# A change to a kernel

A Trainium2 kernel in Tile. Each change is traced through the code before it is run; then its result is given, and at the end why.

## The inputs

From the reference program:

~~~python
D_MODEL = 1024
BATCH = 1
SEQ = 512
DEPTH = 1
CHUNK = 64
S5_WIDTH = 512
S5_GROUP = 16
S5_GROUPS = S5_WIDTH // S5_GROUP
S5_STATE = 64
DT_MIN = 1e-3
DT_MAX = 1e-1
MLA_HEADS = 8
QK_NOPE = 64
QK_ROPE = 32
V_HEAD = 64
Q_LORA = 384
KV_LORA = 256
ROPE_THETA = 10000.0
Q_BLOCK = 128
SGU_WIDTH = 512
SGU_GROUPS = 4
SGU_CHUNK = 128
N_BRANCH = 3
BRANCH_WIDTH = 512
FF_HIDDEN = -(-8 * D_MODEL // (3 * 256)) * 256
DEEPNORM_ALPHA = (2 * DEPTH) ** 0.25
DEEPNORM_BETA = (8 * DEPTH) ** -0.25
LN_EPS = 1e-5
RMS_EPS = 1e-6
NEG_INF = -1e30
IN_WIDTHS = (S5_WIDTH, Q_LORA, KV_LORA, QK_ROPE, SGU_WIDTH, SGU_WIDTH, N_BRANCH * D_MODEL)
IN_OFFSETS = tuple(int(o) for o in np.cumsum(IN_WIDTHS)[:-1])
IN_WIDTH = sum(IN_WIDTHS)
_first_inputs = first_inputs
_narrow_inputs = first_inputs
DEPTH_2 = 2
N_MIXERS = 2
N_ATTN_LAYERS = (DEPTH_2 + 1) // 2
N_MLSTM_LAYERS = DEPTH_2 // 2
DIL_CONFIGS = ((128, 1), (512, 4), (2048, 16))
N_GROUPS = len(DIL_CONFIGS)
ATTN_HEADS = 8
def setup_inputs(seed=0):
    out = dict(first_inputs(seed))
    for name, value in second_inputs(seed + 1).items():
        if name != "x":
            out[name + "_2"] = value
    return out
def setup_inputs(seed=0):
    import zlib
    import numpy as np
    out = dict(_drawn_inputs(seed))
    spreads = {}
    factors = {'s5_b_glu': 8.0,
     'attn_norm_2': 8.0,
     'attn_w_in_2': 8.0,
     'attn_w_out_2': 8.0,
     'mlstm_norm_2': 64.0,
     'mlstm_w_in_2': 64.0,
     'mlstm_conv_w_2': 200.0,
     'mlstm_conv_b_2': 200.0,
     'mlstm_ig_bias_2': 200.0,
     'mlstm_fg_bias_2': 200.0,
     'mlstm_head_gain_2': 200.0,
     'mlstm_w_out_2': 64.0,
     'ffn_norm_2': 8.0,
     'ffn_w_in_2': 8.0,
     'ffn_w_out_2': 8.0}
    for name, (base, spread) in spreads.items():
        noise = np.random.default_rng([zlib.crc32(name.encode()), seed]).standard_normal(out[name].shape)
        drawn = base * np.exp(spread * noise) if base else spread * noise
        out[name] = jnp.asarray(drawn.astype(out[name].dtype))
    for name, factor in factors.items():
        out[name] = (out[name] * factor).astype(out[name].dtype)
    return out
~~~

## The kernel

This version passes the check below. Parts that the changes do not touch are left out, as marked.

~~~python
import math
import numpy as np
import concourse.bass as bass
import concourse.tile as tile
from concourse import mybir
from concourse.masks import make_identity
F32 = mybir.dt.float32
F32R = mybir.dt.float32r
I32 = mybir.dt.int32
AF = mybir.ActivationFunctionType
ALU = mybir.AluOpType
AX = mybir.AxisListType
P = 128
T = 512
NT = 4
D = 1024
KD = 8
FFH = 2816
NEG = -1e30
# ... lines 20 to 33 left out
class Bg:
    def __init__(self, gen, rate=1.0, delay=0.0):
        self.gen = gen
        self.delay = delay
        self.every = 1.0 / rate
        self.at = None
        self.done = False
    def one(self):
        if not self.done:
            try:
                return next(self.gen)
            except StopIteration:
                self.done = True
    def steps(self, now):
        if self.at is None:
            self.at = now + self.delay
        n = 0
        while not self.done and self.at <= now:
            n += 1
            self.at += self.every
        return n
    def hold(self, now, lag):
        if lag:
            self.at = max(self.at, now + lag)
    def finish(self):
        while not self.done:
            self.one()
# ... lines 61 to 98 left out
class Core:
# ... lines 100 to 110 left out
        self.pend = []
        self.bgs = []
# ... lines 113 to 118 left out
    def nm(self, s):
        self.n += 1
        return f"{s}_{self.n}"
    def page(self, shape=None, dt=F32, name="pg"):
        return self.pg.tile(list(shape or [P, 1024]), dt, tag="pg", name=self.nm(name))
    def split_page(self, name="hl", w=512):
        return self.page([P, 2, w], F32R, name)
    def xtile(self, name="xT"):
        return self.xp.tile([P, 4, 2, T], F32R, tag="xT", name=self.nm(name))
    def t2(self, w=512, dt=F32, name="t2"):
        return self.tp.tile([P, 520], dt, tag="t2", name=self.nm(name))[:, :w]
    def small(self, shape, dt=F32, name="s", tag=None, bufs=None):
        return self.sm.tile(list(shape), dt, tag=tag or name, name=self.nm(name), bufs=bufs)
    def ps(self, name="ps"):
        return self.pp.tile([P, 512], F32, tag="ps", name=self.nm(name), bufs=8)
    def split(self, hi, lo, src, hi_eng="act", lo_eng="dve", half=False, later=None):
        nc = self.nc
        if half:
            nc.scalar.activation(hi, src, AF.Copy, scale=0.5)
            nc.vector.scalar_tensor_tensor(lo, src, 0.5, hi.bitcast(F32), op0=ALU.mult, op1=ALU.subtract)
            return
        if hi_eng == "act":
            nc.scalar.copy(hi, src)
        elif hi_eng == "dve":
            nc.vector.tensor_copy(hi, src)
        else:
            nc.gpsimd.tensor_copy(hi, src)
        eng = nc.vector if lo_eng == "dve" else nc.gpsimd
        f = lambda: eng.tensor_tensor(lo, src, hi.bitcast(F32), op=ALU.subtract)
        if later is None:
            f()
        else:
            later.append(f)
# ... lines 152 to 160 left out
    def prefetch(self, n_raw, n_split):
        nc = self.nc
        n_raw, n_split = min(n_raw, len(self.specs)), min(n_split, len(self.specs))
        while self.i_split < n_split or self.i_raw < n_raw:
            if self.i_raw < n_raw and self.i_raw - self.i_split < self.RAW:
                srcs, kt, n, _ = self.specs[self.i_raw]
# ... lines 167 to 209 left out
        self.pend = list(evacs)
# ... lines 211 to 216 left out
        self.bgs = [b for b in self.bgs if not b.done]
    def flush(self):
        for f in self.pend:
            f()
        self.pend = []
    def linear_fm(self, lin, xT, evac):
# ... lines 223 to 240 left out
        if self.left:
# ... lines 242 to 244 left out
            for gi in range(first):
                ents = lin.groups[gi]
                ps = [self.ps("fm") for _ in ents]
                for ci, (k0, kk) in enumerate(ch):
                    hl = self.slab(lin, idx)
# ... lines 250 to 266 left out
        for gi in range(first, len(lin.groups)):
            ents = lin.groups[gi]
            ps = [self.ps("fm") for _ in ents]
            for ci, (k0, kk) in enumerate(ch):
                hl = self.slab(lin, idx)
# ... lines 272 to 281 left out
    def linear_tm(self, lin, xT, evac, tail=2, post=None):
        idx = 0
        for gi, ents in enumerate(lin.groups):
            n = sum(e[1] for e in ents)
            ps = [self.ps("tm") for _ in range(NT)]
# ... lines 287 to 334 left out
        self.bgs = [b for b in self.bgs if not b.done]
    def drain(self, *bgs):
# ... lines 337 to 339 left out
        self.bgs = [b for b in self.bgs if not b.done]
    def rsqrt(self, ms, shape, eng=None):
        eng = eng or self.nc.vector
        p, n = shape
        it = self.small([P, n], I32, "rq_i", tag=f"rq_i{n}", bufs=2)[:p]
        y = self.small([P, n], F32, "rq_y", tag=f"rq_y{n}", bufs=4)[:p]
        t = self.small([P, n], F32, "rq_t", tag=f"rq_t{n}", bufs=2)[:p]
        self.nc.vector.tensor_scalar(it, ms.bitcast(I32), 1, None, op0=ALU.logical_shift_right)
        self.nc.vector.tensor_scalar(it, it, -1, 0x5F3759DF, op0=ALU.mult, op1=ALU.add)
        cur = it.bitcast(F32)
        for _ in range(3):
            if n == 1 and eng is self.nc.vector:
                eng.scalar_tensor_tensor(t, cur, ms, cur, op0=ALU.mult, op1=ALU.mult)
            else:
                eng.tensor_tensor(t, cur, cur, op=ALU.mult)
                eng.tensor_tensor(t, t, ms, op=ALU.mult)
            eng.tensor_scalar(t, t, -0.5, 1.5, op0=ALU.mult, op1=ALU.add)
            eng.tensor_tensor(y, cur, t, op=ALU.mult)
            cur = y
        return y
    def rms_scale(self, src, width, junk):
        nc = self.nc
        ss = self.small([P, 1], F32, "ss", bufs=4)
        nc.scalar.activation(junk, src, AF.Square, accum_out=ss)
        ms = self.small([P, 1], F32, "ms", bufs=4)
        nc.vector.tensor_scalar(ms, ss, 1.0 / width, 1e-6, op0=ALU.mult, op1=ALU.add)
        return self.rsqrt(ms, (P, 1))
    def ln_stats(self, src, width):
        nc = self.nc
        nchunk = width // 512
        st = self.small([P, nchunk, 6], F32, "bst", tag=f"bst{nchunk}", bufs=4)
        for c in range(nchunk):
            nc.vector.bn_stats(st[:, c, :], src[:, c * 512 : (c + 1) * 512])
        mv = self.small([P, 2], F32, "bmv", bufs=4)
        nc.vector.bn_aggr(mv, st)
        ve = self.small([P, 1], F32, "bve", bufs=4)
        nc.vector.tensor_scalar(ve, mv[:, 1:2], 1e-5, None, op0=ALU.add)
        return mv[:, 0:1], self.rsqrt(ve, (P, 1))
    def reduce_angle(self, ang, p0, p1, n):
        nc = self.nc
        sl = slice(p0, p1)
# ... lines 381 to 383 left out
        nc.vector.tensor_scalar(k[sl, :n], k[sl, :n], MAGIC, None, op0=ALU.subtract)
# ... lines 385 to 392 left out
    def sincos(self, r, p0, p1, n, sin_out, cos_out):
        nc = self.nc
        sl = slice(p0, p1)
# ... lines 396 to 403 left out
    def bcast_row(self, row, width, name="bc", page=None):
        pg = page if page is not None else self.page(name=name)
# ... lines 406 to 410 left out
    def fm_pe(self, src, nk=KD):
# ... lines 412 to 418 left out
    def fm_split(self, pss, tiles, t, order="same", hi_eng="act"):
        for ps, x in zip(pss, tiles):
            src = ps.rearrange("p (k q) -> p k q", k=4)
            if order == "same":
                dst = [x[:, :, c, t * P : (t + 1) * P] for c in range(2)]
            elif order == "r2n":
                dst = [x[:, :, c, :].rearrange("p k (l r) -> p k l r", r=4)[:, :, :, t] for c in range(2)]
            else:
                src = ps.rearrange("p (k l r) -> p k l r", k=4, r=4)
                dst = [
                    x[:, :, c, :].rearrange("p k (r l) -> p k l r", r=4)[:, :, 32 * t : 32 * t + 32, :] for c in range(2)
                ]
            self.split(dst[0], dst[1], src, hi_eng=hi_eng)
# ... lines 432 to 443 left out
    def run(self):
# ... lines 445 to 451 left out
        ) as self.xp, tc.tile_pool(name="pg", bufs=self.NPG) as self.pg:
            with tc.manual_schedule():
                self.consts()
                self.plan_all()
                h, xT = self.block1()
                self.block2(h, xT)
    def plan_all(self):
        ins = self.ins
        L = {}
        def pair(c0, n):
            return [[(c0 + 256 * g, P), (c0 + 256 * g + P, P)] for g in range(n)]
        def fm(name, w, K, groups, kt=4, k0=0, rot=0):
            L[name] = self.plan(Lin(w, K, groups, "fm", kt, k0, rot))
        def tm(name, w, K, groups, kt=2, k0=0):
            L[name] = self.plan(Lin(w, K, groups, "tm", kt, k0))
        halves = [[(0, 512)], [(512, 512)]]
        nh = FFH // P // 2
        def ffn(name, w_in, w_out):
            for part in range(2):
                j0 = part * nh
                fm(f"{name}i{part}", w_in, D, [[((j0 + j) * P, P), (FFH + (j0 + j) * P, P)] for j in range(nh)])
                tm(f"{name}o{part}", w_out, nh * P, halves, 2, j0)
        w = ins["w_in"][0]
        tm("sgv", w, D, [[(1696, 512)]])
        fm("sgu", w, D, pair(1184, 2))
        fm("u5", w, D, pair(0, 2))
        tm("cq", w, D, [[(512, 384)]])
        tm("ckv", w, D, [[(896, 288)]])
        fm("gates", w, D, pair(2208, 12))
        fm("br2", ins["w_branch"][0, 2], 512, pair(0, 4))
        fm("glu", ins["s5_w_glu"][0], 512, pair(0, 2))
        fm("br0", ins["w_branch"][0, 0], 512, pair(0, 4))
        fm("br1", ins["w_branch"][0, 1], 512, pair(0, 4))
        tm("wo", ins["w_out"][0], D, halves)
        ffn("f1", ins["ffn_w_in"][0], ins["ffn_w_out"][0])
        w = ins["attn_w_in_2"][0]
        def head(hd):
            fm(f"qk{hd}", w, D, [[(g * 3072 + hd * P, P), (g * 3072 + 1024 + hd * P, P)] for g in range(3)], rot=32)
            tm(f"v{hd}", w, D, [[(g * 3072 + 2048 + hd * P, P) for g in range(3)]])
        self.attn_order = [0, 1, 2, 3, "a0:3", 4, 5, 6, 7, "a3:8"]
        for e in self.attn_order:
            if isinstance(e, int):
                head(e)
            else:
                h0, h1 = (int(x) for x in e[1:].split(":"))
# ... lines 497 to 504 stand in the diff
        self.L = L
    def resid(self, lin, xT, h, gain, first, post=None, stats=None, tail=2):
        nc = self.nc
        def ev(gi, t, ps):
            cs = slice(gi * 512, gi * 512 + 512)
            dst = h[t][:, cs]
            if gain is None:
                nc.vector.tensor_tensor(dst, ps, dst, op=ALU.add)
            else:
                s = self.t2(name="rs")
                nc.vector.tensor_tensor(s, ps, gain[:, cs], op=ALU.mult)
                if first:
                    nc.vector.scalar_tensor_tensor(dst, dst, f32(ALPHA), s, op0=ALU.mult, op1=ALU.add)
                else:
                    nc.vector.tensor_tensor(dst, dst, s, op=ALU.add)
            if stats:
                stats(t, gi)
        self.linear_tm(lin, xT, ev, tail, post)
    def swiglu(self, name, xT, h, gain, first, post=None, stats=None):
        nc = self.nc
        for part in range(2):
            hid = []
            def ev(gi, ps):
# ... lines 528 to 531 left out
                self.split(pg[:, 0, :], pg[:, 1, :], s)
                hid.append(pg)
            self.linear_fm(self.L[f"{name}i{part}"], xT, ev)
            self.flush()
            last = part == 1
            self.resid(
                self.L[f"{name}o{part}"], hid, h, gain, first and part == 0, post if last else None, stats if last else None
            )
            self.flush()
    def rms_post(self, h, gain_row, name, order="same", fp32_out=None):
        nc = self.nc
        g = self.bcast_row(gain_row, D, name + "g")
        ss = self.small([P, NT, 2], name="rss", bufs=2)
# ... lines 545 to 547 left out
        def stats(t, half):
            j = self.t2(name="junk")
            nc.scalar.activation(j, h[t][:, half * 512 : half * 512 + 512], AF.Square, accum_out=ss[:, t, half : half + 1])
        def el1(t):
            ms = self.small([P, 1], name="ms", bufs=4)
            nc.vector.tensor_tensor(ms, ss[:, t, 0:1], ss[:, t, 1:2], op=ALU.add)
            nc.vector.tensor_scalar(ms, ms, 1.0 / D, 1e-6, op0=ALU.mult, op1=ALU.add)
            r = self.rsqrt(ms, (P, 1))
            xn[t] = self.page(name="xn")
            for c in range(2):
                cs = slice(c * 512, c * 512 + 512)
                nc.vector.scalar_tensor_tensor(xn[t][:, cs], h[t][:, cs], r, g[:, cs], op0=ALU.mult, op1=ALU.mult)
        def pe(t):
            if not xts:
                xts.extend(self.xtile() for _ in range(2))
            pss[t] = self.fm_pe(xn[t])
        def el2(t):
            self.fm_split(pss.pop(t), xts, t, order)
        return stats, (el1, pe, el2), xts
class Block1(Core):
# ... lines 568 to 574 left out
        ps = self.ps("ct")
# ... lines 576 to 578 left out
    def first_input(self):
# ... lines 580 to 593 left out
        for k in range(KD):
# ... lines 595 to 603 left out
        xp = [self.page([P, 2, 512], name="xf") for _ in range(4)]
        xf = [xp[k // 2][:, k % 2, :] for k in range(KD)]
        for k in range(KD):
# ... lines 607 to 609 left out
            nc.scalar.copy(xf[k], ps)
        self.prefetch(self.RAW, 0)
        for k in range(KD):
# ... lines 613 to 619 left out
        ps = self.ps("adac")
        for j in range(2):
            for b in range(KD):
# ... lines 623 to 629 left out
        xts = [self.xtile("hT") for _ in range(2)]
        def scaled(k):
            if k < KD:
# ... lines 633 to 636 left out
        for k in range(KD):
            scaled(k + 1)
            self.split(xts[k // 4][:, k % 4, 0, :], xts[k // 4][:, k % 4, 1, :], xf[k])
        for _ in vec_cols:
            pass
        return xts
    def ada_gen(self, j, plus_one, dst, ahead=2, dma=None, eng=None):
# ... lines 644 to 651 left out
        def load(k):
            if k < KD:
# ... lines 654 to 731 left out
        for i, dst in enumerate((sc, sh)):
            nc.sync.dma_start(dst[0].rearrange("(b p) -> b p", p=P), z[:, i, :])
        yield
    def vec_cols(self):
        nc = self.nc
        rows = self.small([40, P], name="vrows", bufs=1)
# ... lines 738 to 744 left out
        ps = self.ps("vc")
# ... lines 746 to 835 left out
        ps = self.ps("s5t")
# ... lines 837 to 910 left out
    def s5_main(self, uf):
# ... lines 912 to 916 left out
        def rows(i):
# ... lines 918 to 1018 left out
        ps = self.ps("sgut")
# ... lines 1020 to 1025 left out
    def sgu_gen(self, sv, su):
        nc = self.nc
        gb = self.page(name="sgb")
# ... lines 1029 to 1034 left out
        mv = self.small([P, NT, 2], name="sgmv", bufs=1)
        yield
        for t in range(NT):
            st = self.small([P, 6], name="sgst", bufs=2)
# ... lines 1039 to 1042 left out
        rs = self.rsqrt(ve, (P, NT))
# ... lines 1044 to 1088 left out
    def rope_fm(self, dst, src, tab, p0, pool=True):
# ... lines 1090 to 1097 left out
        eng.tensor_tensor(dst, t[sl], sh[sl], op=ALU.add)
# ... lines 1099 to 1131 left out
        ps = self.ps("kpeT")
# ... lines 1133 to 1139 left out
    def mla_gen(self, prep, res):
# ... lines 1141 to 1181 left out
            ps = self.ps("mv")
# ... lines 1183 to 1195 left out
        qts, kf, ups, ss_, sm_, pr_, pt_, pts_, ops_ = {}, {}, {}, {}, {}, {}, {}, {}, {}
# ... lines 1197 to 1233 left out
        def s_el(i):
            h, t = divmod(i, 4)
            n = P * (t + 1)
            ss = ss_.pop(i)
# ... lines 1238 to 1245 left out
        def s_exp(i):
            h, t = divmod(i, 4)
            ss, mx = sm_[i]
            dn = sm_[i] = self.small([P, 1], name="mdn", bufs=4)
# ... lines 1250 to 1289 left out
        def o_el(h):
# ... lines 1291 to 1293 left out
            rs = slice(64 * (h % 2), 64 * (h % 2) + 64)
# ... lines 1295 to 1340 left out
        for i, pg in enumerate(res):
            self.dump(f"ymlah{i}", pg[:, 0, :].bitcast(F32))
            self.dump(f"ymlal{i}", pg[:, 1, :].bitcast(F32))
    def block1(self):
        nc = self.nc
        ins = self.ins
        L = self.L
# ... lines 1348 to 1429 left out
        def branch(b, y, first, last):
# ... lines 1431 to 1437 left out
            def ev(gi, ps):
                for mi in range(2):
# ... lines 1440 to 1446 left out
                    if last:
                        pg = self.split_page("mT")
                        d, s = "p (r l) -> p r l", "p (l r) -> p r l"
                        self.split(
# ... lines 1451 to 1455 left out
                load(2 * gi + 2)
                load(2 * gi + 3)
            self.linear_fm(L[f"br{b}"], y, ev)
            self.flush()
        self.grain = 2
        yt = self.xtile("yT")
        for q in range(4):
            self.split(yt[:, q, 0, :], yt[:, q, 1, :], su[q])
# ... lines 1464 to 1467 left out
        for q in range(4):
            nc.scalar.activation(uf[q], uf[q], AF.Gelu_apprx_tanh)
            self.split(zt[:, q, 0, :], zt[:, q, 1, :], uf[q])
        ys5 = []
        def ev_glu(gi, ps):
            for mi in range(2):
                m = 2 * gi + mi
                s = self.t2(name="glu")
                nc.scalar.activation(s, ps[mi], AF.Tanh, bias=self.vc[:, 36 + m : 37 + m], scale=0.5)
                nc.vector.scalar_tensor_tensor(s, s, 1.0, uf[m], op0=ALU.add, op1=ALU.mult)
                pg = self.split_page("ys5")
                self.split(pg[:, 0, :], pg[:, 1, :], s, half=True)
                self.dump(f"ys5{m}", s)
                ys5.append(pg)
        self.linear_fm(L["glu"], XT([zt]), ev_glu)
        self.flush()
# ... lines 1484 to 1496 left out
        st, post, xts = self.ln_post(xr, gg, bb)
# ... lines 1498 to 1502 left out
        self.resid(L["wo"], mT, xr, g1, True, post, st)
        del mT
        self.grain = 4
        self.bgs += [Bg(self.ln_rest(xr, lnr), 1.0, 5.0), Bg(self.ada_gen(5, True, g2), 0.3, 12.0)]
        self.bgs.append(Bg(self.attn_consts(), 0.2, 50.0))
        lg = self.bcast_row(ins["ln2_g"][0], D, "ln2g")
        lb = self.bcast_row(ins["ln2_b"][0], D, "ln2b")
        st, post, nxt = self.ln_rms_post(xr, lg, lb, ins["attn_norm_2"][0])
        self.swiglu("f1", XT(xts), xr, Late(g2), True, post, st)
# ... lines 1512 to 1514 left out
    def ln_stats_to_cols(self, bst, t):
        nc = self.nc
        mv = self.small([P, 2], name="bmv", bufs=4)
        nc.vector.bn_aggr(mv, bst[:, t])
        ve = self.small([P, 1], name="bve", bufs=4)
        nc.vector.tensor_scalar(ve, mv[:, 1:2], 1e-5, None, op0=ALU.add)
        rs = self.rsqrt(ve, (P, 1))
        nb = self.small([P, 1], name="bnb", bufs=4)
        nc.vector.scalar_tensor_tensor(nb, mv[:, 0:1], -1.0, rs, op0=ALU.mult, op1=ALU.mult)
        return rs, nb
    def ln_post(self, xr, gg, bb):
# ... lines 1526 to 1530 left out
        def el1(t):
            rs, nb = self.ln_stats_to_cols(bst, t)
            h2[t] = self.page(name="h2")
            for c in range(2):
                cs = slice(c * 512, c * 512 + 512)
                nc.scalar.activation(xr[t][:, cs], xr[t][:, cs], AF.Identity, bias=nb, scale=rs)
            for c in range(2):
                cs = slice(c * 512, c * 512 + 512)
                nc.vector.tensor_tensor(h2[t][:, cs], xr[t][:, cs], gg[:, cs], op=ALU.mult)
                (nc.gpsimd, nc.vector)[c].tensor_tensor(h2[t][:, cs], h2[t][:, cs], bb[:, cs], op=ALU.add)
        def pe(t):
            if not xts:
                xts.extend(self.xtile() for _ in range(2))
            pss[t] = self.fm_pe(h2[t])
        def el2(t):
            self.fm_split(pss.pop(t), xts, t)
# ... lines 1547 to 1555 left out
    def ln_rms_post(self, xr, lg, lb, gain_row):
# ... lines 1557 to 1562 left out
        def el1(t):
            rs, nb = self.ln_stats_to_cols(bst, t)
            xn[t] = self.page(name="xn")
            ss = self.small([P, 2], name="lrss", bufs=4)
            for c in range(2):
                cs = slice(c * 512, c * 512 + 512)
                nc.scalar.activation(xr[t][:, cs], xr[t][:, cs], AF.Identity, bias=nb, scale=rs)
            for c in range(2):
                cs = slice(c * 512, c * 512 + 512)
                nc.vector.tensor_tensor(xr[t][:, cs], xr[t][:, cs], lg[:, cs], op=ALU.mult)
                (nc.gpsimd, nc.vector)[c].tensor_tensor(xr[t][:, cs], xr[t][:, cs], lb[:, cs], op=ALU.add)
            for c in (1, 0):
                cs = slice(c * 512, c * 512 + 512)
                nc.scalar.activation(xn[t][:, cs], xr[t][:, cs], AF.Square, accum_out=ss[:, c : c + 1])
            ms = self.small([P, 1], name="ms", bufs=4)
            nc.vector.tensor_tensor(ms, ss[:, 0:1], ss[:, 1:2], op=ALU.add)
            nc.vector.tensor_scalar(ms, ms, 1.0 / D, 1e-6, op0=ALU.mult, op1=ALU.add)
            r = self.rsqrt(ms, (P, 1))
            for c in range(2):
                cs = slice(c * 512, c * 512 + 512)
                nc.vector.scalar_tensor_tensor(xn[t][:, cs], xr[t][:, cs], r, g[:, cs], op0=ALU.mult, op1=ALU.mult)
        def pe(t):
            if not xts:
                xts.extend(self.xtile() for _ in range(2))
            pss[t] = self.fm_pe(xn[t])
        def el2(t):
            self.fm_split(pss.pop(t), xts, t)
        return stats, (el1, pe, el2), xts
class Block2(Block1):
    S5_RATE = 0.85
    ADA_AT = 4.0
    ADA_AT2 = 4.5
# ... lines 1595 to 1601 stand in the diff
        nc = self.nc
        mk = [self.page([P, 2, 512], name="amask") for _ in range(2)]
        self.am0 = []
        for r in range(4):
            m = mk[r // 2][:, r % 2, :]
            mv = m.rearrange("p (a b) -> p a b", a=4)
            nc.gpsimd.memset(m, 0.0)
            nc.gpsimd.affine_select(
                mv, mv, pattern=[[-1, 4], [-4, P]], compare_op=ALU.is_ge, fill=NEG, base=r, channel_multiplier=4
            )
            nc.gpsimd.affine_select(
                mv, mv, pattern=[[1, 4], [4, P]], compare_op=ALU.is_ge, fill=NEG, base=128 - r, channel_multiplier=-4
            )
# ... lines 1615 to 1631 left out
        ps = self.ps("oh")
# ... lines 1633 to 1644 left out
    def dil_attn(self, h, xT):
        nc = self.nc
        ins = self.ins
        L = self.L
        scale = f32(P ** -0.5)
        oT = {}
        def qk_gen(hd, g, ps, S):
            yield
            fs = [self.t2(name="qkf") for _ in range(2)]
            J = self.t2(name="qkj")
            sh = self.t2(name="qks")
            for i in range(2):
                nc.scalar.copy(J[64 + 32 * i : 96 + 32 * i], ps[i][96:128])
            jr = slice(64, 128)
            nc.vector.stream_shuffle(sh[jr], J[jr], self.ROT)
            for i in range(2):
                nc.scalar.copy(fs[i][0:96], ps[i][0:96])
# ... lines 1662 to 1666 left out
            hl = []
            for i, f in enumerate(fs):
                nc.scalar.copy(f[96:128], J[64 + 32 * i : 96 + 32 * i])
                pg = self.split_page("qk")
                self.split(pg[:, 0, :], pg[:, 1, :], f)
                hl.append(pg)
            q, k = hl
            yield 2
            for half in range(2 if g == 0 else 1):
                pss = []
                for r in range(NT):
                    rs = slice(r * P, r * P + P)
                    if g == 0:
                        if r // 2 == half:
                            ss = self.ps("as")
                            pss.append(ss)
                            self.mm3(ss, (q[:, 0, rs], q[:, 1, rs]), (k[:, 0, :], k[:, 1, :]), True, True)
                    else:
                        if r == 0:
                            ss = self.ps("as")
                            pss.append(ss)
                        self.mm3(ss[:, rs], (q[:, 0, rs], q[:, 1, rs]), (k[:, 0, rs], k[:, 1, rs]), True, True)
# ... lines 1689 to 1699 left out
                if g == 2:
                    self.bgs.append(Bg(soft_gen(hd, S), 1.0))
                yield
        def soft_gen(hd, S):
            dn = {}
            for k in range(NT + 1):
                yield
                if k < NT:
# ... lines 1708 to 1711 left out
                    dn[k] = self.small([P, 1], name="adn", bufs=4)
                    nc.scalar.activation(s, s, AF.Exp, bias=mx, scale=scale, accum_out=dn[k])
                if k >= 1:
                    rd = self.small([P, 1], name="ard", bufs=4)
                    nc.vector.reciprocal(rd, dn[k - 1])
# ... lines 1717 to 1719 left out
            for b in range(6):
# ... lines 1721 to 1725 left out
                self.split(pg[:, 0, :], pg[:, 1, :], pt)
                pts.append(pg)
                yield 2 if b == 5 else 1
            vs = vals.pop(hd)
# ... lines 1730 to 1735 left out
            for b in (4, 5):
                gs = slice((b - 3) * P, (b - 2) * P)
                for r in range(NT):
                    rs = slice(r * P, r * P + P)
                    v = vs[r]
                    self.mm3(ops[:, rs], (v[:, 0, gs], v[:, 1, gs]), (pts[b][:, 0, rs], pts[b][:, 1, rs]), False, b == 5 and r == NT - 1)
                yield
                if b == 5:
                    o = self.split_page("oT")
                    self.split(o[:, 0, :], o[:, 1, :], ops)
# ... lines 1746 to 1749 left out
        class Outs:
            def __init__(self, h0):
                self.h0 = h0
            def __getitem__(self, k):
                while self.h0 + k not in oT:
                    core.idle()
                return oT[self.h0 + k]
        for e in self.attn_order:
            if isinstance(e, int):
                hd = e
                S = [None] * NT
                def ev_qk(g, ps, hd=hd, S=S):
                    self.bgs.append(Bg(qk_gen(hd, g, ps, S), 1.0))
                self.linear_fm(L[f"qk{hd}"], xT, ev_qk)
                vs = vals[hd] = []
                def ev_v(gi, t, ps, vs=vs, hd=hd):
                    pg = self.page([P, 2, 384], F32R, "av")
                    self.split(pg[:, 0, :], pg[:, 1, :], ps[:, :384])
                    vs.append(pg)
                self.linear_tm(L[f"v{hd}"], xT, ev_v)
                self.flush()
            else:
                h0, h1 = (int(x) for x in e[1:].split(":"))
                st = post = None
                if h1 == 8:
                    st, post, nxt = self.rms_post(h, ins["ffn_norm_2"][0], "fn")
                self.resid(L[e], Outs(h0), h, None, False, post, st, tail=1)
                self.flush()
                for hd in range(h0, h1):
                    oT.pop(hd)
        return XT(nxt)
    def mlstm_prep(self, out):
# ... lines 1782 to 1784 left out
        rows = self.t2(name="vrows")
        nc.gpsimd.dma_start(rows[0:32, :P], ins["mlstm_conv_w_2"][0].rearrange("j (m p) -> (j m) p", p=P))
        nc.gpsimd.dma_start(rows[32:40, :P], ins["mlstm_conv_b_2"][0].rearrange("(m p) -> m p", p=P))
        nc.gpsimd.dma_start(rows[40:48, :P], ins["mlstm_head_gain_2"][0].rearrange("(m p) -> m p", p=P))
# ... lines 1789 to 1792 left out
        gb = self.small([40, 1], name="gbias", bufs=1)
        nc.gpsimd.dma_start(gb[0:8, :], ins["mlstm_ig_bias_2"][0].unsqueeze(1))
        nc.gpsimd.dma_start(gb[32:40, :], ins["mlstm_fg_bias_2"][0].unsqueeze(1))
# ... lines 1796 to 1798 left out
        nc.tensor.transpose(pc[:, :48], rows[:48, :P], self.ident[:48, :48])
# ... lines 1800 to 1802 left out
        wgh = self.t2(320, F32R, "wgh").rearrange("p (k n) -> p k n", k=8)
        wgl = self.t2(320, F32R, "wgl").rearrange("p (k n) -> p k n", k=8)
        self.split(wgh, wgl, wg)
        out.extend([cw, gb, wgh, wgl])
        yield
    def mlstm_rows(self, xT, gb, wgh, wgl, R):
        nc = self.nc
        gps = self.ps("gps")
        for k in range(KD):
            self.mm3(
                gps[:40, :], (wgh[:, k, :], wgl[:, k, :]), (xT[k][:, 0, :], xT[k][:, 1, :]), k == 0, k == KD - 1
            )
        yield
        rp = [self.page([8, 2, 512], name="mrow") for _ in range(5)]
        ig, lf, b, A, M, wi, wsr, em, d0, tm = (rp[i // 2][:, i % 2, :] for i in range(10))
# ... lines 1818 to 1820 left out
        nc.vector.tensor_scalar(ig, gps[0:8], gb[0:8, :], None, op0=ALU.add)
        nc.vector.tensor_scalar(lf, gps[32:40], gb[32:40, :], None, op0=ALU.add)
        nc.vector.tensor_scalar(tm, lf, -1.0, None, op0=ALU.mult)
        nc.vector.tensor_tensor(tm, tm, lf, op=ALU.max)
        nc.scalar.activation(tm, tm, AF.Exp, scale=-1.0)
        yield
        yield
        nc.vector.tensor_scalar(tm, tm, 1.0, None, op0=ALU.add)
        nc.scalar.activation(tm, tm, AF.Ln)
        yield
        yield
        nc.vector.scalar_tensor_tensor(lf, lf, 0.0, tm, op0=ALU.min, op1=ALU.subtract)
        nc.vector.tensor_tensor_scan(b, d0, lf, 0.0, op0=ALU.mult, op1=ALU.add)
        nc.vector.tensor_tensor(A, ig, b, op=ALU.subtract)
        nc.vector.memset(tm, 0.0)
        nc.vector.tensor_copy(c3(tm)[:, 1:8, 0:1], c3(b)[:, 0:7, 63:64])
        nc.vector.tensor_tensor_scan(M, tm, A, 0.0, op0=ALU.add, op1=ALU.max)
# ... lines 1838 to 1842 left out
        nc.vector.tensor_tensor(cs, mp, ml, op=ALU.subtract)
# ... lines 1844 to 1846 left out
        nc.vector.tensor_tensor(c3(wi), mp.unsqueeze(2).to_broadcast([8, 8, 64]), c3(M), op=ALU.subtract)
        nc.scalar.activation(wi, wi, AF.Exp)
        nc.vector.tensor_tensor(c3(wsr), c3(A), ml.unsqueeze(2).to_broadcast([8, 8, 64]), op=ALU.subtract)
# ... lines 1850 to 1854 left out
        self.split(Ms[:8, 0, :], Ms[:8, 1, :], M)
# ... lines 1856 to 1872 left out
        tps = self.ps("mtc")
        for t in range(NT):
            for i, src in enumerate((A, wi, wsr, em)):
                nc.tensor.transpose(
                    tps[:, (t * 4 + i) * 8 : (t * 4 + i) * 8 + 8], src[:, t * P : t * P + P], self.ident[:8, :8]
                )
        csp = self.ps("mcs")
        for p in range(4):
            nc.tensor.matmul(csp[:, p * 8 : p * 8 + 8], sel[:, 2 * p : 2 * p + 2, :].rearrange("r h x -> r (h x)"), cs, start=True, stop=True)
        yield
        mc = self.small([P, NT, 4, 8], name="mcols", bufs=1)
        nc.vector.tensor_copy(mc.rearrange("p a b c -> p (a b c)"), tps[:, :128])
        csc = self.small([P, 32], name="mcsc", bufs=1)
# ... lines 1886 to 1896 stand in the diff
            g, i = divmod(j, 4)
            ts_ = slice(i * P, i * P + P)
            pg = self.page([P, 2, 4, P], F32R, "mqks")
            for b in range(2):
                for e in range(2):
                    self.split(pg[:, 0, 2 * b + e, :], pg[:, 1, 2 * b + e, :], qkf[4 * b + 2 * g + e][:, ts_])
            qk[j] = pg
            md = self.t2(1024 // 2, F32R, "mdia"), self.t2(512, F32R, "mdib")
            for a in range(2):
                nc.gpsimd.tensor_tensor(
                    md[a][:8].rearrange("h (e t) -> h e t", e=4),
                    Ms[:8, a, ts_].bitcast(F32).unsqueeze(1).to_broadcast([8, 4, P]),
                    sel[:, 4 * g : 4 * g + 4, 0:1].to_broadcast([8, 4, P]),
# ... lines 1910 to 1912 left out
        def a_pe(j):
            g, i = divmod(j, 4)
            ts_ = slice(i * P, i * P + P)
            kp, ep = self.ps("mkt"), self.ps("mE")
            for e in range(2):
                nc.tensor.transpose(kp[:, e * P : e * P + P], qkf[4 + 2 * g + e][:, ts_], self.ident)
            e3 = ep.rearrange("p (e t) -> p e t", e=4)
            nc.tensor.matmul(e3, self.idr, mk.unsqueeze(1).to_broadcast([P, 4, P]), start=True, stop=False)
            md = wt.pop(j)
# ... lines 1922 to 1924 left out
        def a_el(j):
            g, i = divmod(j, 4)
            kp, ep = pe.pop("a")
# ... lines 1928 to 1941 left out
            hl = self.t2(512, F32R, "mkws").rearrange("p (a b) -> p a b", a=2)
            self.split(hl[:, 0, :], hl[:, 1, :], k)
            kw[j] = hl
        def b_pe(j):
            s = qk[j]
            pss = [self.ps("mS") for _ in range(2)]
            for e in range(2):
                for a, b, st, sp in ((0, 0, True, False), (0, 1, False, False), (1, 0, False, True)):
                    for par in range(2):
                        rs = slice(64 * par, 64 * par + 64)
                        nc.tensor.matmul(
                            pss[par][:, e * P : e * P + P], s[rs, a, 2 + e, :], s[rs, b, e, :], start=st, stop=sp
                        )
            pe["b"] = pss
        def b_el(j):
            pss = pe.pop("b")
            w = wt.pop(j)
# ... lines 1959 to 1964 left out
            self.split(pg[:, 0, :], pg[:, 1, :], w)
            sm[j] = pg
        def u_pe(u):
            j, e = divmod(u, 2)
            g, i = divmod(j, 4)
            vv = vx[i][g]
            ups = [self.ps("mU") if 2 * i + c < 7 else None for c in range(2)]
            for a, b, st, sp in ((0, 0, True, False), (0, 1, False, False), (1, 0, False, True)):
                for c in range(2):
                    if ups[c] is not None:
                        ss = slice(64 * c, 64 * c + 64)
                        nc.tensor.matmul(
                            ups[c][:, :260],
                            kw[j][ss, a, e * P : e * P + P],
                            vv[ss, b, 2 * e : 2 * e + 2, :].rearrange("p h d -> p (h d)"),
                            start=st, stop=sp,
                        )
            pe["u"] = ups
        def u_el(u):
            j, e = divmod(u, 2)
# ... lines 1985 to 2006 stand in the diff
            g, i = divmod(j, 4)
            vv = vx[i][g]
            bk = [self.ps("mo") for _ in range(2)]
            for h in range(2):
                es = slice((2 * e + h) * P, (2 * e + h) * P + P)
                self.mm3(
                    bk[h][:, 260:390],
                    (sm[j][:, 0, es], sm[j][:, 1, es]),
                    (vv[:, 0, 2 * e + h, :], vv[:, 1, 2 * e + h, :]),
                    True,
                    True,
                )
            chl = inter.pop(u)
            for c in range(2):
                if chl[c] is not None:
                    self.mm3(
                        bk[c][:, :260],
                        (qk[j][:, 0, e, :], qk[j][:, 1, e, :]),
                        (chl[c][:, 0, :], chl[c][:, 1, :]),
                        True,
                        True,
                    )
            pe["o"] = bk
        def o_el(u):
            j, e = divmod(u, 2)
            g, i = divmod(j, 4)
            bk = pe.pop("o")
            if j % 2 == 0 and e == 0:
                num[j] = self.page([P, 2, 4, 130], name="num")
                num[j + 1] = num[j][:, 1]
                num[j] = num[j][:, 0]
            it = self.t2(260, name="mint")
# ... lines 2039 to 2051 stand in the diff
            g, i = divmod(j, 4)
# ... lines 2053 to 2061 stand in the diff
            ss = self.small([P, 4], name="mss", bufs=2)
            jk = self.t2(name="junk")
            for e in range(4):
# ... lines 2065 to 2073 stand in the diff
            g, e = divmod(k, 4)
            for i in range(NT):
                nc.tensor.transpose(ps[:, i * P : i * P + P], num[4 * g + i][:, e, 0:128], self.ident)
            pe["f"] = ps
        def fin_el(k):
            pg = self.split_page("mh")
            d, s = "p (r l) -> p r l", "p (l r) -> p r l"
            f = self.t2(name="mf")
            nc.vector.tensor_tensor(f, pe.pop("f"), og[k], op=ALU.mult)
# ... lines 2083 to 2129 stand in the diff
        L = self.L
        cw, gb, wgh, wgl = prep
        hsp = self.dr.tile([NT, P, D], F32, name="hspill")
        for t in range(NT):
# ... lines 2134 to 2147 stand in the diff
                a = self.t2(name="ca")
                nc.vector.tensor_scalar(a, ps[mi], cw[:, 24 + m : 25 + m], None, op0=ALU.mult)
                for j in (2, 1, 0):
                    nc.vector.scalar_tensor_tensor(
                        a, x[:, j : j + T], cw[:, j * 8 + m : j * 8 + m + 1], a, op0=ALU.mult, op1=ALU.add
                    )
                nc.scalar.activation(qkf[m], a, AF.Silu, bias=cw[:, 32 + m : 33 + m])
# ... lines 2155 to 2181 stand in the diff
        h = []
        for t in range(NT):
            pg = self.page(name="h")
            nc.gpsimd.dma_start(pg[:, :D], hsp[t])
            h.append(pg)
        core = self
        class Late:
            def __getitem__(s, k):
                while k not in mh:
                    core.idle()
                return mh[k]
        st, post, nx = self.rms_post(h, ins["ffn_norm_2"][1], "gn")
        self.resid(L["mwo"], Late(), h, None, False, post, st)
        return h, XT(nx)
    def final(self, h):
        nc = self.nc
        g = self.bcast_row(self.ins["final_norm_2"], D, "fing")
        ss = self.small([P, NT, 2], name="rss", bufs=2)
        ov = self.out[0].rearrange("(l r) d -> r l d", r=4)
        def stats(t, half):
            j = self.t2(name="junk")
            nc.scalar.activation(j, h[t][:, half * 512 : half * 512 + 512], AF.Square, accum_out=ss[:, t, half : half + 1])
        def el1(t):
            ms = self.small([P, 1], name="ms", bufs=4)
            nc.vector.tensor_tensor(ms, ss[:, t, 0:1], ss[:, t, 1:2], op=ALU.add)
            nc.vector.tensor_scalar(ms, ms, 1.0 / D, 1e-6, op0=ALU.mult, op1=ALU.add)
            r = self.rsqrt(ms, (P, 1))
            xn = self.page(name="xn")
            for c in range(2):
                cs = slice(c * 512, c * 512 + 512)
# ... lines 2212 to 2214 left out
    def block2(self, h, xT):
        ins = self.ins
        def dump(n, h):
            for t in range(NT):
                self.dump(f"{n}_{t}", h[t][:, :D])
        xT = self.dil_attn(h, xT)
        dump("h_a", h)
        st, post, nx = self.rms_post(h, ins["mlstm_norm_2"][0], "mn", "r2n")
        prep = []
        self.bgs.append(Bg(self.mlstm_prep(prep), 1.0))
        self.swiglu("f2", xT, h, None, False, post, st)
        dump("h_f", h)
        h, xT = self.mlstm(h, XT(nx, True), prep)
        dump("h_m", h)
        st, post, _ = self.final(h)
        self.swiglu("f3", xT, h, None, False, post, st)
# ... lines 2231 to 2271 left out
~~~

## The check

Each version is built for the chip and then run in the instruction-level simulator with its race detector on. The run must end, and the outputs must be finite and agree with the reference within bounds. A version can fail by a data race, a semaphore race, a deadlock, NaN or inf, wrong values, a read of memory that it has not written, or a refusal by the build. The simulator fills memory that was never written with NaN and refuses most reads of bytes that still belong to an earlier tile. Tile gives a tile its slot at its first write; tiles of one tag take their slots in the order in which the code first writes them, while other ready work may be reordered; a deadlock over slots is found when the kernel is built.

## Change 1, to the kernel above

~~~diff
--- before.py
+++ after.py
@@ -497,8 +497,9 @@
                 tm(e, ins["attn_w_out_2"][0], (h1 - h0) * P, halves, 2, h0)
         ffn("f2", ins["ffn_w_in_2"][0], ins["ffn_w_out_2"][0])
         w = ins["mlstm_w_in_2"][0]
-        fm("mqk", w, D, pair(0, 4))
-        tm("mv", w, D, [[(1024, 512)], [(1536, 512)]])
+        for g in range(2):
+            fm(f"mqk{g}", w, D, [[((4 * b + 2 * g + e) * P, P) for e in range(2)] for b in range(2)])
+            tm(f"mv{g}", w, D, [[(1024 + 512 * g, 512)]])
         fm("mo", w, D, [[(2048 + k * P, P)] for k in range(KD)], kt=8)
         tm("mwo", ins["mlstm_w_out_2"][0], D, halves)
         ffn("f3", ins["ffn_w_in_2"][1], ins["ffn_w_out_2"][1])
@@ -1595,7 +1596,7 @@
     SGU_RATE = 0.5
     Y_AT = 2
     ADA_RATE = 1.0
-    MLSTM_RATE = 1.0
+    MLSTM_RATE = 2.2
     MLA_RATE = 1.0
     grain = 4
     def attn_consts(self):
@@ -1886,11 +1887,12 @@
         nc.vector.tensor_copy(csc, csp[:, :32])
         R.update(mc=mc, csc=csc, Ms=Ms, sel=sel, neg=neg, mk=mk)
         yield
-    def mlstm_core(self, qkf, vx, og, R, mh):
+    def mlstm_core(self, qkf, vx, og, R, mh, ready):
         nc = self.nc
         mc, csc, Ms, sel, neg, mk = (R[k] for k in ("mc", "csc", "Ms", "sel", "neg", "mk"))
-        Cst = self.page([P, 4, 260], name="Cst")
-        nc.gpsimd.memset(Cst, 0.0)
+        Cst = [self.page([P, 4, 260], name="Cst") for _ in range(3)]
+        for C in Cst:
+            nc.gpsimd.memset(C, 0.0)
         qk, kw, wt, sm, num, inter = {}, {}, {}, {}, {}, {}
         pe = {}
         def split_qk(j):
@@ -1985,22 +1987,22 @@
             g, i = divmod(j, 4)
             p = 2 * g + e
             ups = pe.pop("u")
-            C = Cst[:, p, :]
-            chl = []
+            C = [Cst[n][:, p, :] for n in (i % 2, 2, (i + 1) % 2)]
+            chl = [None, None]
             for c in range(2):
                 if 2 * i + c > 0:
-                    hl = self.t2(520, F32R, name="chl").rearrange("p (a b) -> p a b", a=2)
-                    self.split(hl[:, 0, :], hl[:, 1, :], C)
-                    chl.append(hl)
-                else:
-                    chl.append(None)
+                    chl[c] = self.t2(520, F32R, name="chl").rearrange("p (a b) -> p a b", a=2)
+                    nc.scalar.copy(chl[c][:, 0, :], C[c])
                 if ups[c] is not None:
                     for h in range(2):
                         es, cs_ = slice(64 * h, 64 * h + 64), slice(130 * h, 130 * h + 130)
                         k = p * 8 + 2 * i + c
                         nc.vector.scalar_tensor_tensor(
-                            C[es, cs_], C[es, cs_], csc[es, k : k + 1], ups[c][es, cs_], op0=ALU.mult, op1=ALU.add
+                            C[c + 1][es, cs_], C[c][es, cs_], csc[es, k : k + 1], ups[c][es, cs_], op0=ALU.mult, op1=ALU.add
                         )
+            for c in range(2):
+                if chl[c] is not None:
+                    nc.vector.tensor_tensor(chl[c][:, 1, :], C[c], chl[c][:, 0, :].bitcast(F32), op=ALU.subtract)
             inter[u] = chl
         def o_pe(u):
             j, e = divmod(u, 2)
@@ -2039,13 +2041,15 @@
             for h in range(2):
                 cs_ = slice(130 * h, 130 * h + 130)
                 hd = 4 * g + 2 * e + h
-                dst = num[j][:, 2 * e + h, :]
                 for c in range(2):
                     rows = slice(64 * c, 64 * c + 64)
                     if 2 * i + c > 0:
                         nc.scalar.activation(it[rows, cs_], bk[c][rows, cs_], AF.Copy, scale=mc[rows, i, 1, hd : hd + 1])
-                    else:
-                        nc.vector.tensor_copy(dst[rows], bk[h][rows, 260:390])
+            for h in range(2):
+                cs_ = slice(130 * h, 130 * h + 130)
+                dst = num[j][:, 2 * e + h, :]
+                if i == 0:
+                    nc.vector.tensor_copy(dst[0:64], bk[h][0:64, 260:390])
                 rows = slice(64, 128) if i == 0 else slice(0, 128)
                 nc.vector.tensor_tensor(dst[rows], bk[h][rows, 260:390], it[rows, cs_], op=ALU.add)
         def norm(j):
@@ -2053,9 +2057,11 @@
             nm = num[j]
             dn = self.small([P, 2, 4], name="mdn2", bufs=2)
             dv = nm[:, :, 128:129].rearrange("p h o -> p (h o)")
-            nc.vector.tensor_scalar(dn[:, 0, :], dv, -1.0, None, op0=ALU.mult)
-            nc.vector.tensor_tensor(dn[:, 0, :], dn[:, 0, :], dv, op=ALU.max)
+            nc.vector.scalar_tensor_tensor(dn[:, 0, :], dv, -1.0, dv, op0=ALU.mult, op1=ALU.max)
             nc.vector.tensor_tensor(dn[:, 0, :], dn[:, 0, :], mc[:, i, 3, 4 * g : 4 * g + 4], op=ALU.max)
+            return dn
+        def norm1(j, dn):
+            nm = num[j]
             nc.vector.reciprocal(dn[:, 1, :], dn[:, 0, :])
             hv = nm[:, :, 0:128]
             nc.vector.tensor_tensor(hv, hv, dn[:, 1, :].unsqueeze(2).to_broadcast([P, 4, P]), op=ALU.mult)
@@ -2065,9 +2071,10 @@
                 nc.scalar.activation(jk[:, :P], nm[:, e, 0:128], AF.Square, accum_out=ss[:, e : e + 1])
             return ss
         def norm2(j, ss):
+            nc.gpsimd.tensor_scalar(ss, ss, 1.0 / P, 1e-6, op0=ALU.mult, op1=ALU.add)
+            return self.rsqrt(ss, (P, 4), nc.gpsimd)
+        def norm3(j, rs):
             hv = num[j][:, :, 0:128]
-            nc.vector.tensor_scalar(ss, ss, 1.0 / P, 1e-6, op0=ALU.mult, op1=ALU.add)
-            rs = self.rsqrt(ss, (P, 4))
             nc.vector.tensor_tensor(hv, hv, rs.unsqueeze(2).to_broadcast([P, 4, P]), op=ALU.mult)
         def fin_pe(k):
             ps = self.ps("tr")
@@ -2083,47 +2090,56 @@
             self.split(pg[:, 0, :].rearrange(d, r=4), pg[:, 1, :].rearrange(d, r=4), f.rearrange(s, r=4), half=True)
             mh[k] = pg
         split_qk(0)
-        pend = None
-        fins = []
-        for s in range(-2, 22):
+        stages = [norm, norm1, norm2, norm3]
+        pend = []
+        fins = list(range(KD))
+        s = -2
+        while s < 21 or fins:
             a = s // 2 + 1 if s % 2 == 0 and s < 14 else None
             b = (s + 1) // 2 if s % 2 and s < 14 else None
             u = s if 0 <= s < 16 else None
             o = s - 1 if 1 <= s < 17 else None
-            if s == 14:
-                fins += [0, 1, 2, 3]
-            if s == 18:
-                fins += [4, 5, 6, 7]
-            f = fins.pop(0) if fins else None
+            if (a == 4 or b == 3) and "qk" not in ready or u == 8 and vx[NT - 1][1] is None:
+                yield
+                yield
+                continue
+            if u is not None:
+                u_pe(u)
+                yield
+                u_el(u)
+                yield
+            f = None
             if a is not None:
                 a_pe(a)
             if b is not None:
                 b_pe(b)
-            if u is not None:
-                u_pe(u)
-            if o is not None:
-                o_pe(o)
-            if f is not None:
+            elif fins and s >= 12 + 8 * (fins[0] // 4) and fins[0] in og:
+                f = fins.pop(0)
                 fin_pe(f)
             yield
-            if u is not None:
-                u_el(u)
             if a is not None:
                 a_el(a)
             if b is not None:
                 b_el(b)
                 if b + 1 < 8:
                     split_qk(b + 1)
-            if pend:
-                norm2(*pend)
-                pend = None
+            if f is not None:
+                fin_el(f)
+            yield
+            if o is not None:
+                o_pe(o)
+            yield
             if o is not None:
                 o_el(o)
                 if o % 2 == 1:
-                    pend = (o // 2, norm(o // 2))
-            if f is not None:
-                fin_el(f)
-            yield
+                    pend.append((o // 2, None, 0))
+            todo, pend = pend, []
+            for j, v, st in todo:
+                v = stages[st](j) if st == 0 else stages[st](j, v)
+                if st < 3:
+                    pend.append((j, v, st + 1))
+            yield
+            s += 1
     def mlstm(self, h, xT, prep):
         nc = self.nc
         ins = self.ins
@@ -2134,14 +2150,15 @@
             nc.gpsimd.dma_start(hsp[t], h[t][:, :D])
         del h
         R = {}
-        rg = Bg(self.mlstm_rows(xT, gb, wgh, wgl, R), 0.5, 5.0)
+        rg = Bg(self.mlstm_rows(xT, gb, wgh, wgl, R), 1.0, 5.0)
         self.bgs.append(rg)
         qkp = [self.page([P, 2, 512], name="mqk") for _ in range(4)]
         qkf = [qkp[m // 2][:, m % 2, :] for m in range(8)]
-        def conv_gen(gi, ps):
+        ready = set()
+        def conv_gen(g, b, ps):
             for mi in range(2):
                 yield
-                m = 2 * gi + mi
+                m = 4 * b + 2 * g + mi
                 x = self.t2(520, name="cx")
                 nc.gpsimd.memset(x[:, 0:3], 0.0)
                 nc.scalar.copy(x[:, 3:515], ps[mi])
@@ -2155,27 +2172,34 @@
                 if m >= 4:
                     nc.gpsimd.tensor_scalar(qkf[m], qkf[m], 0.125, None, op0=ALU.mult)
                 yield
-        def ev_qk(gi, ps):
-            self.bgs.append(Bg(conv_gen(gi, ps), 1.0))
-        self.linear_fm(L["mqk"], xT, ev_qk)
+            if g == 1 and b == 1:
+                ready.add("qk")
+        def ev_qk(g):
+            return lambda b, ps: self.bgs.append(Bg(conv_gen(g, b, ps), 1.0))
+        self.linear_fm(L["mqk0"], xT, ev_qk(0))
         vx = [[None] * 2 for _ in range(NT)]
-        def ev_v(gi, t, ps):
+        def ev_v(g, t, ps):
             pg = self.page([P, 2, 4, 130], F32R, "vx")
             nc.gpsimd.memset(pg[:, 0, :, 128:129].bitcast(F32), 1.0)
             nc.gpsimd.memset(pg[:, 0, :, 129:130].bitcast(F32), 0.0)
             nc.gpsimd.memset(pg[:, 1, :, 128:130].bitcast(F32), 0.0)
             self.split(pg[:, 0, :, 0:128], pg[:, 1, :, 0:128], ps.rearrange("p (h d) -> p h d", h=4))
-            vx[t][gi] = pg
-        self.linear_tm(L["mv"], xT, ev_v)
+            vx[t][g] = pg
+        self.linear_tm(L["mv0"], xT, lambda gi, t, ps: ev_v(0, t, ps))
         self.flush()
         self.drain(*self.bgs)
-        ogp = [self.page([P, 2, 512], name="og") for _ in range(4)]
-        og = [ogp[k // 2][:, k % 2, :] for k in range(KD)]
+        ogp = []
+        og = {}
         def ev_o(k, ps):
+            og[k] = ogp[k // 2][:, k % 2, :]
             nc.scalar.activation(og[k], ps[0], AF.Tanh, scale=0.5)
             nc.vector.tensor_scalar(og[k], og[k], 1.0, cw[:, 40 + k : 41 + k], op0=ALU.add, op1=ALU.mult)
         mh = {}
-        self.bgs.append(Bg(self.mlstm_core(qkf, vx, og, R, mh), self.MLSTM_RATE))
+        self.bgs.append(Bg(self.mlstm_core(qkf, vx, og, R, mh, ready), self.MLSTM_RATE))
+        self.linear_fm(L["mqk1"], xT, ev_qk(1))
+        self.linear_tm(L["mv1"], xT, lambda gi, t, ps: ev_v(1, t, ps))
+        self.flush()
+        ogp.extend(self.page([P, 2, 512], name="og") for _ in range(4))
         self.linear_fm(L["mo"], xT, ev_o)
         self.flush()
         del xT, og, ogp, qkf, qkp
~~~

### Trace

**Step 1. The hunks in order.**
- plan_all: `mqk` (4 groups) and `mv` (2 groups) become `mqk0, mv0, mqk1, mv1`.
- `MLSTM_RATE` goes from 1.0 to 2.2.
- mlstm_core: a `ready` argument is added, and `Cst` becomes three zeroed pages (tag pg, 4160 bytes per partition each).
- u_el: the state rotates through three pages, and the `chl` low halves (tag t2) are made after the updates.
- o_el: the `it` writes come first, then the `dst` writes.
- norm is split into norm, norm1, norm2 and norm3, with part on gpsimd.
- Driver loop: new order, waits on `ready`, `vx` and `og`, five yields per step.
- mlstm: conv indices, two halves, the core started before the second half, `og` as a dict.

**Step 2. Weight columns and consumption order.** For g=0 the groups are blocks (0,1) and (4,5). For g=1 they are (2,3) and (6,7). conv_gen uses `m = 4 * b + 2 * g + mi`: g=1, b=1, mi=1 gives m=7 and column 7·128. `split_qk` reads `qkf[4 * b + 2 * g + e]`, the same numbering. The columns of `mv{g}` are 1024+512g, stored in `vx[t][g]`. The specs are planned as mqk0, mv0, mqk1, mv1, mo, and the calls follow that order. Slab widths stay at 256 and 512.

mqk0 now has two groups. The `first` count under `if self.left:` in linear_fm is computed in left-out lines. A value above 2 would index past the groups; the printed lines do not show it.

**Step 3. Does the core read g=1 data before it is traced?** The core is appended after `self.drain(*self.bgs)`, so R and the g=0 convolutions are complete. `split_qk(0)` reads m = 0, 1, 4, 5. The first g=1 use is `split_qk(4)`, traced after b_el(3) at s=5. At s=5, b=(5+1)//2=3, and `b == 3 ... "qk" not in ready` holds the step before any work. The flag is set at the end of conv_gen(1, 1). conv_gen(1, 0) was queued one group earlier at the same rate and has the same yields, so it is ahead.

u_pe(8) reads `vx[0][1]`. At u==8 the loop holds until `vx[NT - 1][1]` exists, and t=3 is the last evacuation. Both holds yield and leave s unchanged, so nothing is skipped.

**Step 4. Pipeline order by hand.**
- s=-2: a=0 produces kw[0] and its weight.
- s=-1: b=0 produces sm[0], then split_qk(1).
- s=0: u_pe(0) uses kw[0]; then a=1.
- s=1: u=1, b=1, o_pe(0) uses sm[0] and inter[0].
- s=6: u=6 uses kw[3], made by a=3 at s=4; a=4 uses the md from split_qk(4) at s=5.
- s=15: u=15, o=14. s=16: o=15.

Every producer is traced before its consumer. `pe["u"]`, `pe["a"]`, `pe["b"]`, `pe["f"]` and `pe["o"]` are each popped before the same key is set again.

**Step 5. State rotation.** For i=0, C = Cst[0], Cst[2], Cst[1]. At c=0 there is no chl, and Cst[2] = Cst[0]·decay + update. At c=1 the high half is copied from Cst[2], then Cst[1] is written. For i=1, C = Cst[1], Cst[2], Cst[0], so the start is the previous end. chl[0] reads C[0], which this call never writes. chl[1] reads C[1], which the c=1 update only reads. The late subtractions therefore see the values that the high halves saw.

At i=3, c=1, ups[1] is None; only C[1] is read. Updates touch only diagonal blocks (rows 64h, columns 130h), while chl copies all 260 columns. The off-diagonal part must be zero in all three pages, and `for C in Cst: nc.gpsimd.memset(C, 0.0)` makes it so. At i=1, Cst[2] is rewritten after its low-half read, a write-after-read that Tile tracks. Slices per p = 2g+e are disjoint, so g=1 starts at i=0 with Cst[0] still zero? Cst[0][:, 2] is only ever written with p=2, so yes.

**Step 6. o_el.** At i=0, rows 0:64 of `it` are never written. The add uses rows 64:128, and rows 0:64 come from the copy. For i>0 both c halves fill all 128 rows before the add. The values match the former order.

**Step 7. Norm stages and operands.** max(-dv, dv) is |dv|, both inputs on the same partitions. Job j runs norm at s=2j+2, norm1 at 2j+3, norm2 at 2j+4 and norm3 at 2j+5. `mdn2` and `mss` have two buffers, and each lives one step. gpsimd in norm2 and rsqrt touches only small SBUF tiles; the Trainium skill's PSUM page bars GpSimd from PSUM only. With n=4 the rsqrt loop takes the tensor_tensor path. The bit shift stays on vector. All the work of norm2 and the rsqrt is elementwise on the same partitions.

For j=3 norm3 is at s=11, and fin 0 is allowed from s=12. For j=7 norm3 is at s=19, and fin 4 from s=20. `fins[0] in og` precedes `og[k]` in fin_el, and ev_o writes the tile in the call that adds the key.

**Step 8. Does the loop end?** Fins 0 to 3 can go at s = 12, 14, 15, 16, or later if og lags. Fins 4 to 7 go from s=20. `while s < 21 or fins` continues with yields until all are made. Late calls idle() until then, when all og keys exist. conv_gen reads `qkf` through a cell, but it was queued before the eight mo groups, and has only a few yields.

**Step 9. PSUM slots.** The tag ps has eight. The core holds at most 2 (u), then 2 to 3 (a or b, plus f), then 2 (o), less than the former 7. During mv1 the foreground takes 4, a convolution 2 and the core 2, which is 8. A remainder of conv_gen(1, 0) could make 9. Pacing lines are left out, so that overlap is not established.

**Step 10. t2 and pg slots.** o_pe(u-1) now follows u_el(u), so four chl tiles live instead of two, beside two kw and two md. During g=1 convolutions `cx` and `ca` add more. Cst adds two pages. The bufs of tp and NPG are in left-out lines, so no total can be formed. A shortage could be a slot deadlock at build. Faster mlstm_rows and earlier consumption work the other way.

**Step 11. Forecast.** No printed line gives a wrong value, unwritten read or untracked race. The riskiest new access is the late low-half subtraction on C[0] and C[1], closed by `for n in (i % 2, 2, (i + 1) % 2)` with the three memsets. What remains is slot pressure in t2, pg and ps, with deadlock the likeliest failure. The forecast is a pass.

Verdict before the run: it passes the check (chance of passing: 75 in 100).

### Result

The version passed the check.

## Why change 1 passed

A near version read memory that it had not written, or went out of bounds:

~~~text
RuntimeError: Attempt to read data for sbuf tensor Cmid_2795_16543 (id: 2169) accessed memory that's potentially conflicting with
  - chl_2753_16341 (line 129, 
~~~

From that version to this one:

~~~diff
--- before.py
+++ after.py
@@ -1891,7 +1891,7 @@
         nc = self.nc
         mc, csc, Ms, sel, neg, mk = (R[k] for k in ("mc", "csc", "Ms", "sel", "neg", "mk"))
-        Cst = [self.page([P, 4, 260], name="Cst") for _ in range(2)]
-        nc.gpsimd.memset(Cst[0], 0.0)
-        nc.gpsimd.memset(Cst[1], 0.0)
+        Cst = [self.page([P, 4, 260], name="Cst") for _ in range(3)]
+        for C in Cst:
+            nc.gpsimd.memset(C, 0.0)
         qk, kw, wt, sm, num, inter = {}, {}, {}, {}, {}, {}
         pe = {}
@@ -1988,8 +1988,5 @@
             p = 2 * g + e
             ups = pe.pop("u")
-            C = [Cst[i % 2][:, p, :], None, Cst[(i + 1) % 2][:, p, :]]
-            C[1] = self.t2(260, name="Cmid")
-            if i < 2:
-                nc.gpsimd.memset(C[1], 0.0)
+            C = [Cst[n][:, p, :] for n in (i % 2, 2, (i + 1) % 2)]
             chl = [None, None]
             for c in range(2):
@@ -2117,5 +2114,5 @@
             if b is not None:
                 b_pe(b)
-            elif fins and s >= 13 + 4 * (fins[0] // 4) and fins[0] in og:
+            elif fins and s >= 12 + 8 * (fins[0] // 4) and fins[0] in og:
                 f = fins.pop(0)
                 fin_pe(f)
~~~

The place most easily broken is the state between the two chunks of a step. `nc.scalar.copy(chl[c][:, 0, :], C[c])` and the later subtraction read all 260 columns on all 128 partitions. The update writes only `C[c + 1][es, cs_]`: rows 64h to 64h+63, columns 130h to 130h+129. The other two blocks must hold zeros that something else wrote.

Here C[1] is `Cst[2][:, p, :]`, a slice of a page that lives through the whole core. `for C in Cst: nc.gpsimd.memset(C, 0.0)` clears it once and no update touches its off-diagonal blocks, so every read finds written bytes.

The near version took C[1] as a fresh `self.t2(260, name="Cmid")` on each call and cleared it only under `if i < 2:`. From i=2 on, the off-diagonal blocks of a new tile were never written. The message names a read of a `Cmid` tile meeting bytes of a `chl` tile; both come from tag t2. That the blamed read is the full-width copy at i=2 or later is likely, since the message is cut there.

The deciding rule comes from the checker's statement: most reads of bytes that still belong to an earlier tile are refused. The rotation keeps the values right too: C[0] is never written in the call and C[1] is final before the c=1 copy. The simulator pass does not settle behaviour on the chip.

The trace in hindsight. The forecast was right. Step 5 decided it: it noted that `chl` copies all 260 columns while updates touch diagonal blocks, and closed this with the memset of all three pages, the very point where the near version failed.

Step 1 is false in "five yields per step": a step with u has six, one without u has four.

Step 9 is false in "less than the former 7": the old loop added fins only at s=14 and s=18, when a and b are None, so its peak was 2+2+2 = 6.

The result settles the slot doubts of steps 9 and 10 and the `first` doubt of step 2 for this build. Steps 2, 9 and 10 rested on left-out lines (`first`, the pacing, the pool sizes), and the pass there was an estimate.

To carry over. When an update writes only some blocks of a state tile and a later copy reads it whole, check who writes the remaining blocks for each new tile on every trip; a page cleared once and kept is safe where a rotating tile cleared only on early trips is not.
